# A change to a kernel

A Trainium2 kernel in Tile. Each change is traced through the code before it is run; then its result is given, and at the end why.

## The inputs

From the reference program:

~~~python
D_MODEL = 1024
BATCH = 1
SEQ = 512
DEPTH = 1
D_FF = 2816
HEAD_DIM = 64
NSA_HEADS = 8
NSA_KV_GROUPS = 2
NSA_HPG = NSA_HEADS // NSA_KV_GROUPS
CMP_BLOCK = 32
CMP_STRIDE = 16
CMP_HIDDEN = 256
SEL_BLOCK = 64
SEL_TOP_N = 16
SEL_Q_BLOCK = 64
WINDOW = 512
WIN_Q_BLOCK = 128
FOX_HEADS = 8
FOX_Q_BLOCK = 128
MEM_LEN = 256
MEM_HEADS = 4
MEM_HEAD_DIM = D_MODEL // MEM_HEADS
NUM_BUCKETS = 32
MAX_DISTANCE = 128
RMS_EPS = 1e-6
NEG_INF = -1e30
FORCE_BONUS = 1e4
NSA_Q = NSA_HEADS * HEAD_DIM
NSA_KV = NSA_KV_GROUPS * HEAD_DIM
FOX_W = FOX_HEADS * HEAD_DIM
IN_SPLITS = (NSA_Q, NSA_KV, NSA_KV, NSA_KV, NSA_KV, NSA_KV, NSA_KV, 3 * NSA_HEADS,
             FOX_W, FOX_W, FOX_W, FOX_HEADS, D_MODEL, D_MODEL)
IN_WIDTH = NSA_Q + 6 * NSA_KV + 3 * NSA_HEADS + 3 * FOX_W + FOX_HEADS + 2 * D_MODEL
DEPTH_2 = 2
N_HEADS = 16
N_KV_HEADS = 4
GROUP = N_HEADS // N_KV_HEADS
ATTN_WIDTH = N_HEADS * HEAD_DIM
KV_WIDTH = N_KV_HEADS * HEAD_DIM
WINDOW_2 = 128
BLOCK = 128
def setup_inputs(seed=0):
    out = dict(first_inputs(seed))
    for name, value in second_inputs(seed + 1).items():
        if name != "x":
            out[name + "_2"] = value
    return out
def setup_inputs(seed=0):
    import zlib
    import numpy as np
    out = dict(_drawn_inputs(seed))
    spreads = {}
    factors = {'ffn1_norm': 6.493,
     'mix_norm': 6.283,
     'cmp_pos_k': 5.714,
     'mem_q_norm': 8.0,
     'mem_kv_norm': 8.0,
     'ffn2_norm': 7.308,
     'norm_g_2': 2.905,
     'attn_sinks_2': 8.0}
    for name, (base, spread) in spreads.items():
        noise = np.random.default_rng([zlib.crc32(name.encode()), seed]).standard_normal(out[name].shape)
        drawn = base * np.exp(spread * noise) if base else spread * noise
        out[name] = __import__('jax').numpy.asarray(drawn.astype(out[name].dtype))
    for name, factor in factors.items():
        out[name] = (out[name] * factor).astype(out[name].dtype)
    return out
~~~

## The kernel

This version passes the check below. Parts that the changes do not touch are left out, as marked.

~~~python
import math
from contextlib import ExitStack
import numpy as np
import concourse.bass as bass
import concourse.tile as tile
from concourse import mybir
from concourse._compat import with_exitstack
F32 = mybir.dt.float32
F32R = mybir.dt.float32r
BF16 = mybir.dt.bfloat16
AF = mybir.ActivationFunctionType
OP = mybir.AluOpType
AX = mybir.AxisListType
P = 128
S = 512
DM = 1024
# ... lines 17 to 19 left out
HD = 64
ML = 256
# ... lines 22 to 31 left out
def tile_net(ctx: ExitStack, tc: tile.TileContext, A: dict, out: bass.AP):
# ... lines 33 to 40 left out
    def nm(s):
        uid[0] += 1
        return f"{s}_{uid[0]}"
# ... lines 44 to 51 left out
    def trb():
        return bank("tr")
    def pvb():
        return bank("pv")
    def tmp(dt=F32):
        return tp.tile([P, S], dt, tag="t", bufs=5, name=nm("t"))
    def small(w, tag):
        return tp.tile([P, w], F32, tag=tag, bufs=4, name=nm(tag))
    def copy(o, i, scale=1.0):
        nc.scalar.activation(o, i, AF.Copy, scale=scale)
    def low(o, i, h):
        nc.vector.tensor_sub(o, i, h.bitcast(F32))
    def split(oh, ol, t, scale=None):
        if scale is None:
            copy(oh, t)
            low(ol, t, oh)
        else:
# ... lines 69 to 74 stand in the diff
                         wp.tile([P, DM], F32R, tag="wl", name=nm("wl")))
        for z in range(cuts):
            c = slice(n * z // cuts, n * (z + 1) // cuts)
            nc.sync.dma_start(raw[:, c], src[:, c])
            split(hi[:, c], lo[:, c], raw[:, c])
        return hi, lo
    def three(o, sh, sl, mh, ml, start, stop):
        nc.tensor.matmul(o, sh, mh, start=start, stop=False)
        nc.tensor.matmul(o, sh, ml, start=False, stop=False)
        nc.tensor.matmul(o, sl, mh, start=False, stop=stop)
    def gemm_steps(o, src, kts, mh, ml, m=P, ws=None):
        base = 0
        while base < kts:
            n = min(KD, kts - base)
            hi, lo = ws or weights(src[:, base * m : (base + n) * m], n * m)
            ws = None
            for k in range(n):
                c = slice(k * m, (k + 1) * m)
                three(o, hi[:, c], lo[:, c], mh[base + k], ml[base + k],
                      base + k == 0, base + k == kts - 1)
                yield
            base += n
    def gemm(*args, **kw):
        for _ in gemm_steps(*args, **kw):
            pass
    def advance(steps, n):
        for _ in range(n):
            next(steps)
    class Backlog:
        def __init__(self):
            self.jobs = []
        def add(self, steps, n):
            self.jobs.append([steps, n])
# ... lines 108 to 110 left out
        def fill(self, n):
            while n > 0 and self.jobs:
# ... lines 113 to 117 left out
                if job[1] == 0:
                    for _ in job[0]:
# ... lines 120 to 124 left out
    class Unit:
        def __init__(self, scores, turns, products, needs=()):
            self.scores, self.turns, self.products = scores, turns, products
            self.needs = needs
    def run(units, backlog, tail=6, lag=2, look=2):
        slots = sum(len(u.scores) for u in units) + tail
        at = 0
        starts = []
        for u in units:
            starts.append((at, u))
# ... lines 135 to 137 left out
        slot = 0
        rate = 0.0
        def one_slot(score):
            nonlocal rate
            while starts and starts[0][0] <= slot + look:
                for job in starts.pop(0)[1].needs:
                    backlog.need(job)
            rate += backlog.left() / max(1, slots - slot)
# ... lines 146 to 149 left out
            if turns and turns[0][0] <= slot:
                _, t, p = turns.pop(0)
                t()
                if p:
                    products.append((slot + 1, p))
            backlog.fill(int(rate) - half)
            rate -= int(rate)
            if products and products[0][0] <= slot:
                products.pop(0)[1]()
        for u in units:
            for sc in u.scores:
                one_slot(sc)
                slot += 1
            for t, p in zip(u.turns, u.products):
                turns.append((slot + lag - 1, t, p))
        while turns or products:
            one_slot(None)
            slot += 1
    def square_in(acc, t, first, last=False, scale=1.0):
        n = t.shape[-1]
        if first:
            nc.scalar.activation(acc, t, AF.Square, scale=scale)
        else:
            q = tmp()
            nc.scalar.activation(q[:, :n], t, AF.Square, scale=scale)
# ... lines 175 to 180 left out
    def refined(lg, v, r):
        n = v.shape[-1]
        r0 = tmp()
        nc.scalar.activation(r0[:, :n], lg, AF.Exp, scale=-0.5)
# ... lines 185 to 188 left out
    def pieces(acc):
# ... lines 190 to 192 left out
        split(ah, al, acc)
# ... lines 194 to 213 left out
    def prep_tile(k, t, gain_col, acc):
        split(xh[k], xl[k], t, gain_col)
# ... lines 216 to 228 left out
    def out_project(src, yh, yl, next_tile, scale=None):
        def body(m, t):
            b = mmb()
            gemm(b, src[m], len(yh), yh, yl)
            if scale is not None:
                nc.vector.scalar_tensor_tensor(t, t, scale[0](m), scale[1], op0=OP.mult,
# ... lines 235 to 243 left out
    def token_major_steps(src, col, toks, sh, sl, dst, before=None):
        banks = [pvb() for _ in range(toks // 2)]
        for q in range(2):
            hi, lo = weights(src[q])
            for t in range(toks):
                b = banks[t // 2][:, 256 * (t % 2) : 256 * (t % 2) + 256]
                tk = slice(t * P, (t + 1) * P)
                for k4 in range(4):
                    k = 4 * q + k4
                    c = slice(k4 * 256, k4 * 256 + 256)
# ... lines 254 to 256 left out
                    mm(b, sh[k][:, tk], hi[:, c], start=first, stop=False, skip_group_check=True)
                    mm(b, sh[k][:, tk], lo[:, c], start=False, stop=False, skip_group_check=True)
                    mm(b, sl[k][:, tk], hi[:, c], start=False, stop=last, skip_group_check=True)
                    yield
# ... lines 261 to 266 left out
    def token_major(*args):
        for _ in token_major_steps(*args):
            pass
    def store_v(vt, heads):
        def dst(t, b, col):
            split(vt[:, t, heads[0] : heads[1], 0, :], vt[:, t, heads[0] : heads[1], 1, :],
                  b.rearrange("p (h d) -> p h d", d=HD), col)
        return dst
    def pair_cols(t):
        return t.rearrange("p a d -> p (a d)")
    def ffn(wgu, wd, acc, next_tile, ws=(), aside=None):
        with area("ffn") as fp:
            hh = [fp.tile([P, S], F32R, name=nm("hh")) for _ in range(NF)]
            hl = [fp.tile([P, S], F32R, name=nm("hl")) for _ in range(NF)]
            r = new_rstd()
            def up_gate(f, pg, pu):
# ... lines 283 to 287 left out
                split(hh[f], hl[f], h)
            extra = aside(fp) if aside else iter(())
            for f in range(NF):
# ... lines 291 to 299 left out
                for _ in steps:
# ... lines 301 to 304 left out
                    held = f, pg, pu
                else:
                    up_gate(f, pg, pu)
            def body(m, t):
                pd = mmb()
                gemm(pd, wd[m], NF, hh, hl)
                u = tmp()
                nc.vector.scalar_tensor_tensor(u, pd, 0.5, r, op0=OP.mult, op1=OP.mult)
                nc.vector.tensor_add(t, t, u)
            return residual(body, next_tile)
    def causal_unit(pp, qk, e, bias, diag, coef, v, first, last, open_acc, close_acc, needs=()):
        rows = slice(64 * e, 64 * e + 64)
        st = {}
        def score(i):
            def go():
                if i == 0:
# ... lines 321 to 333 stand in the diff
                nc.vector.tensor_tensor_reduce(
                    out=sc[:, :n], in0=b[:, :n], in1=bias(i), op0=OP.add, op1=OP.min,
                    scale=-1.0, scalar=3e38, accum_out=nmx[:, i : i + 1])
                w = pr[:, OFF[i] : OFF[i] + n]
                nc.scalar.activation(w, sc[:, :n], AF.Exp, scale=-1.0,
                                     bias=nmx[:, i : i + 1], accum_out=sm[:, i : i + 1])
                if i % 2:
                    g = slice(i - 1, i + 1)
                    nc.vector.reciprocal(sm[:, g], sm[:, g])
                    if coef is not None:
                        nc.vector.tensor_mul(sm[:, g], sm[:, g], coef[:, g])
                    for z in (i - 1, i):
                        w = pr[:, OFF[z] : OFF[z] + P * (z + 1)]
                        nc.gpsimd.tensor_scalar(w, w, sm[:, z : z + 1], 1.0, op0=OP.mult,
                                                op1=OP.mult)
            return go
        def turn(j):
            def go():
# ... lines 352 to 359 left out
                split(ph[:, :n], pl[:, :n], b[:, :n])
# ... lines 361 to 373 left out
        return Unit([score(i) for i in n4], [turn(j) for j in n4], [product(j) for j in n4], needs)
# ... lines 375 to 384 left out
    def fold(acc_b, o, e):
        t = tmp()
        copy(t[0:64, :], acc_b[64:128, :])
        nc.vector.tensor_add(o[64 * e : 64 * e + 64, :], acc_b[0:64, :], t[0:64, :])
    def bias_rows(fp):
# ... lines 390 to 394 left out
        yield
# ... lines 396 to 404 left out
    def forget(gf, bfc):
# ... lines 406 to 409 left out
        nc.scalar.activation(ab[0:8, :], ab[0:8, :], AF.Exp, scale=-1.0)
# ... lines 411 to 425 left out
        st = cp.tile([P, DM], F32, name=nm("st"))
# ... lines 427 to 439 left out
    def compress_steps(mp, sh, sl, which, kch, kcl, vcb, tails):
        b = mmb()
        for q in range(4):
            hi, lo = weights(A["cw1"][which, q])
            for k in range(4):
                kt = 4 * q + k
                c = slice(64 * (kt % 8), 64 * (kt % 8) + 64)
                d = slice(256 * k, 256 * k + 256)
                three(b[0:64, :256], sh[kt // 8][:, c], sl[kt // 8][:, c], hi[:, d], lo[:, d],
                      kt == 0, kt == 15)
                if kt % 2:
                    yield
        u = mp.tile([64, 256], F32, name=nm("u"))
        cub = tmp()[0:64, :256]
        copy(u, b[0:64, :256])
        nc.vector.tensor_mul(cub, u, u)
        nc.vector.tensor_scalar(cub, cub, 0.044715, 1.0, op0=OP.mult, op1=OP.add)
        nc.vector.tensor_mul(cub, cub, u)
        nc.scalar.activation(cub, cub, AF.Tanh, scale=math.sqrt(2.0 / math.pi))
        nc.vector.scalar_tensor_tensor(u, cub, 1.0, u, op0=OP.add, op1=OP.mult)
        def tail():
            bt = trb()
            for k in range(2):
                nc.tensor.transpose(bt[:, 64 * k : 64 * k + 64], u[0:64, P * k : P * (k + 1)],
                                    ident[0:64, 0:64])
            hT = tmp()
            nc.vector.tensor_scalar(hT[:, :P], bt[:, :P], 0.5, None, op0=OP.mult)
            w2 = tmp()
            b2 = trb()
            if which == 0:
                nc.sync.dma_start(w2[:, :256], A["cw2k"])
                for k in range(2):
                    nc.tensor.matmul(b2[:, :64], w2[:, P * k : P * (k + 1)],
# ... lines 473 to 479 stand in the diff
                    nc.tensor.matmul(b2[0:64, :64], hT[:, 64 * k : 64 * k + 64],
                                     w2[:, 64 * k : 64 * k + 64], start=k == 0, stop=k == 1)
                for g in range(2):
                    rw = slice(32 * g, 32 * g + 32)
                    split(vcb[rw, g, 0, :], vcb[rw, g, 1, :], b2[rw, :64])
        tails.append(tail)
    def mixer(acc, rep, next_tile, aside):
        with area("mix") as mp:
            ofh = [mp.tile([P, S], F32R, tag=f"of{k}", name=nm("ofh")) for k in range(4)]
            ofl = [mp.tile([P, S], F32R, tag=f"of{4 + k}", name=nm("ofl")) for k in range(4)]
            spare = [[[(tp if t == "xs" else mp).tile([P, S], F32R, tag=t, bufs=3 if t == "xs" else 1,
                                                      name=nm("st")) for t in z] for z in w]
# ... lines 492 to 498 stand in the diff
            vcb = mp.tile([64, 2, 2, HD], F32R, name="vcb")
            nc.vector.memset(vcb.bitcast(F32), 0.0)
            valid = mp.tile([P, NQ], F32, name="valid")
            nc.sync.dma_start(valid, A["c_valid"])
            bfc = mp.tile([8, 1], F32, name="bfc")
            nc.sync.dma_start(bfc, A["bforget"])
# ... lines 505 to 511 stand in the diff
                if scale is None:
# ... lines 513 to 519 stand in the diff
                nc.vector.tensor_mul(t, b, r)
                nc.scalar.activation(t, t, AF.Tanh, scale=0.5)
            def up_steps(t, src, oh, ol):
                b = mmb()
                yield from gemm_steps(b, src, 4, oh, ol)
                nc.vector.scalar_tensor_tensor(t, t, 1.0, b, op0=OP.add, op1=OP.mult)
            def once(go):
                go()
                yield
            def each(steps):
                for _ in steps:
                    pass
            log = Backlog()
            with area("fox") as fp:
                vf = fp.tile([P, NQ, 8, 2, HD], F32R, name="vf")
                with area("cmp") as cp:
                    bb = []
                    for which in range(2):
                        bb.append(mmb())
# ... lines 539 to 542 left out
                        each(steps)
# ... lines 544 to 549 left out
                    each(steps)
                    cdram = forget(gf, bfc)
                    sts = []
                    for which in range(2):
                        t = tmp()
                        nc.vector.tensor_mul(t, bb[which], r)
                        sts.append(blocks(cp, t, which))
                    bt = trb()
                    for i in range(NQ):
                        nc.tensor.transpose(bt[:, 32 * i : 32 * i + 32],
                                            gf[0:32, P * i : P * (i + 1)], ident[0:32, 0:32])
                    nc.scalar.activation(gates, bt[:, :P].rearrange("p (i c) -> p i c", c=32),
                                         AF.Tanh, scale=0.5)
                    nc.vector.tensor_scalar(gates, gates, 0.5, 0.5, op0=OP.mult, op1=OP.add)
                    each(token_major_steps(A["mvf"][1], rcol, NQ, xh, xl, store_v(vf, (4, 8))))
                    for st, (sh, sl) in zip(sts, spare):
                        for z in range(2):
                            t = st[:, S * z : S * z + S]
                            tc.keep_in_program_order(nc.scalar.activation(sh[z], t, AF.Copy))
                            low(sl[z], t, sh[z])
                with area("foxq") as xp, area("att") as ap:
                    units = []
# ... lines 572 to 580 stand in the diff
                                    h = 2 * p + e
# ... lines 582 to 589 stand in the diff
                            each(later(0, 0, qk))
                            each(later(0, 1, qk))
                            needs = ()
                            tails = []
                            for which in range(2):
                                log.add(compress_steps(mp, *spare[which], which, kch, kcl, vcb,
                                                       tails), KD)
                        else:
                            needs = [log.add(later(p, z, qk), KD) for z in range(2)]
                        units += fox_units(p, xp, ap, qk, vf, ofh, ofl, needs)
                        if 0 < p < 3:
                            log.add(once(lambda: tails.pop(0)()), 1)
                        if p == 3:
                            for m in range(5):
                                log.add(gate_steps(24 + m, yf[m]), KD)
                    log.fill(4)
                    run(units, log)
            with area("nsa") as np_, area("att") as ap:
# ... lines 608 to 614 stand in the diff
                    sgs.append(mp.tile([P, S], F32, tag=f"of{m}", name=nm("sg")))
                    yield from gate_steps(16 + m, sgs[m])
                side = ([(gate_steps(24 + m, yf[m]), KD) for m in range(5, KD)]
                        + [(up_steps(yf[m], A["upf"][m], ofh, ofl), 4) for m in range(KD)]
                        + [(side_steps(m), KD) for m in range(KD)])
                units = []
# ... lines 621 to 634 stand in the diff
                        while log.left() < 36 * p - 20:
                            log.add(*side.pop(0))
                        needs = (log.add(query_steps(p, st), KD),)
                    units += nsa_units(np_, ap, p, st, ks, vsw, kch, kcl, vcb, gates, valid, on[p],
                                       needs)
                for a in side[:-1]:
                    log.add(*a)
                run(units, log)
                log.add(*side[-1])
                log.fill(1000)
            with area("gate") as gp:
                onh = [gp.tile([P, S], F32R, name=nm("onh")) for _ in range(4)]
                onl = [gp.tile([P, S], F32R, name=nm("onl")) for _ in range(4)]
                yh = [gp.tile([P, S], F32R, name=nm("yh")) for _ in range(KD)]
                yl = [gp.tile([P, S], F32R, name=nm("yl")) for _ in range(KD)]
                for k in range(4):
                    split(onh[k], onl[k], on[k])
                for m in range(KD):
                    sg = sgs[m]
                    each(up_steps(sg, A["upn"][m], onh, onl))
                    nc.vector.tensor_add(sg, sg, yf[m])
                    split(yh[m], yl[m], sg, 0.5)
                def step(m, t, a):
                    next_tile(m, t, a)
                    if m:
                        next(aside)
                return out_project(A["mout"], yh, yl, step)
    def fox_units(p, xp, ap, qk, vf, ofh, ofl, needs):
        res = {}
        units = []
        for e in range(2):
            h = 2 * p + e
            def close(acc_b, e=e):
                if e == 0:
                    res["o"] = xp.tile([P, S], F32, tag="o", bufs=1, name=nm("o"))
                fold(acc_b, res["o"], e)
# ... lines 671 to 677 stand in the diff
        return units
    def nsa_bias(np_, p, rep, st):
        tb = []
        bc = np_.tile([P, NQ, 2, 32], F32, tag="bc", bufs=2, name=nm("bc"))
        nc.gpsimd.memset(bc, NEG)
        for e in range(2):
            t = np_.tile([P, S], F32, tag=f"tb{e}", bufs=2, name=nm("tb"))
            row = rep[4 * e + p, 0:1, 127 : 127 + S]
            nc.sync.dma_start(t, bass.AP(tensor=row.tensor, offset=row.offset,
                                         ap=[[639, P], [1, S]]))
            tb.append(t)
            for i in range(NQ):
                n = 8 * i + 7
                s0 = 415 - P * i
                nc.gpsimd.tensor_copy(bc[:, i, e, :n], t[:, s0 : s0 + 16 * (n - 1) + 1 : 16])
        st["tb"], st["bc"] = tb, bc
    def nsa_units(np_, ap, p, st, ks, vsw, kch, kcl, vcb, gates, valid, o, needs):
        def score(half):
# ... lines 696 to 703 stand in the diff
                pc = st["pc"] = np_.tile([P, 8, 32], F32, tag="pc", bufs=2, name=nm("pc"))
                b = trb()
                for i in range(NQ):
                    nc.tensor.transpose(b[:, 64 * i : 64 * i + 64],
                                        st["s"][0:64, P * i : P * (i + 1)], ident[0:64, 0:64])
                nc.vector.tensor_add(pc, b[:, :256].rearrange("p (a c) -> p a c", c=32),
                                     st["bc"].rearrange("p i e c -> p (i e) c"))
                cmx = small(8, "cmx")
                nc.vector.tensor_reduce(out=cmx, in_=pc, axis=AX.X, op=OP.max)
                nc.vector.tensor_sub(pc, pc, cmx.unsqueeze(2).to_broadcast([P, 8, 32]))
                nc.scalar.activation(pc, pc, AF.Exp)
                csm = small(8, "csm")
                nc.vector.tensor_reduce(out=csm, in_=pc, axis=AX.X, op=OP.add)
                nc.vector.reciprocal(csm, csm)
                c3 = csm.rearrange("p (i e) -> p i e", e=2)
                nc.vector.tensor_mul(c3, c3, valid.unsqueeze(2).to_broadcast([P, NQ, 2]))
                for z in range(2):
# ... lines 721 to 723 left out
        def turn():
            pc = st["pc"]
            bt = trb()
            for i in range(NQ):
                nc.tensor.transpose(bt[0:64, P * i : P * (i + 1)],
                                    pc[:, 2 * i : 2 * i + 2, :].rearrange("p e c -> p (e c)"),
                                    ident)
            pch = np_.tile([64, S], F32R, tag="pch", bufs=1, name=nm("pch"))
            pcl = np_.tile([64, S], F32R, tag="pcl", bufs=1, name=nm("pcl"))
            split(pch, pcl, bt[0:64, :])
            st["ph"] = pch, pcl
        units = [Unit([score(0), score(1)], [turn], [None], needs)]
        for e in range(2):
            h = 4 * e + p
            def lead(acc_b, e=e):
                vc = pair_cols(vcb[:, e])
                nc.tensor.matmul(acc_b, vc, st["ph"][0], start=True, stop=False)
                nc.tensor.matmul(acc_b, vc, st["ph"][1], start=False, stop=False)
# ... lines 742 to 748 stand in the diff
                    (lambda acc_b, e=e: fold(acc_b, o, e)) if br == 1 else None))
        return units
    def mem_tokens(late):
        kp = late.enter_context(area("memkv", "right"))
        mh = [kp.tile([P, ML], F32R, name=nm("mh")) for _ in range(KD)]
        ml = [kp.tile([P, ML], F32R, name=nm("ml")) for _ in range(KD)]
        macc = new_acc()[:, :ML]
        for k in range(KD):
            mt = tmp()[:, :ML]
            nc.sync.dma_start(mt, A["memT"][P * k : P * (k + 1), :])
            split(mh[k], ml[k], mt, gcol("memkv", k))
            square_in(macc, mt, k == 0)
            if k % 2:
                yield
        mp = pieces(macc)
        yield
        mr = kp.tile([P, ML], F32, name="mr")
        rstd(mp, mr)
        yield
        mcol = kp.tile([P, 2], F32, name="mcol")
        columns(mr, mcol, 2)
        yield
        yield mh, ml, mr, mcol
    def mem_attention(acc, mem, late, next_tile):
        mh, ml, mr, mcol = mem
        with area("mem") as mp:
            kh = [mp.tile([P, ML], F32R, name=nm("kh")) for _ in range(KD)]
            kl = [mp.tile([P, ML], F32R, name=nm("kl")) for _ in range(KD)]
            vh = [mp.tile([P, DM], F32R, name=nm("vh")) for _ in range(2)]
            vl = [mp.tile([P, DM], F32R, name=nm("vl")) for _ in range(2)]
            for m in range(KD):
# ... lines 780 to 784 left out
                split(kh[m], kl[m], t[:, :ML])
            for cb in range(4):
                def dst(t, b, col):
                    c = slice(256 * cb, 256 * cb + 256)
                    split(vh[t][:, c], vl[t][:, c], b, col)
                token_major(A["mv"][cb], mcol, 2, mh, ml, dst)
            late.close()
            with area("memq") as mq:
                oh = [mq.tile([P, S], F32R, name=nm("oh")) for _ in range(KD)]
                ol = [mq.tile([P, S], F32R, name=nm("ol")) for _ in range(KD)]
                r = new_rstd()
                log = Backlog()
                def query_steps(h, k, qk, mid=None):
                    hi, lo = (mq.tile([P, S], F32R, tag=f"q{k}{z}", bufs=2, name=nm("q"))
                              for z in range(2))
                    qk[k] = hi, lo
                    b = mmb()
                    steps = gemm_steps(b, A["mq"][2 * h + k], KD, xh, xl)
                    if mid:
                        for _ in range(4):
                            next(steps)
                            yield
                        mid()
                    yield from steps
                    t = tmp()
                    nc.vector.tensor_mul(t, b, r)
                    split(hi, lo, t)
                units = []
                for h in range(4):
                    qk = {}
                    needs = []
                    for k in range(2):
                        steps = query_steps(h, k, qk,
                                            (lambda: rstd(acc, r)) if h + k == 0 else None)
                        if h == 0:
                            for _ in steps:
                                pass
                        else:
                            needs.append(log.add(steps, KD))
                    units.append(mem_unit(mq, h, qk, kh, kl, vh, vl, oh, ol, needs))
                run(units, log, tail=0, look=1)
                return out_project(A["mo"], oh, ol, next_tile)
    def mem_unit(mp, h, qk, kh, kl, vh, vl, oh, ol, needs):
        st = {}
        def score(i2):
            def go():
# ... lines 831 to 836 left out
                for z in range(2):
                    i = 2 * i2 + z
                    c = slice(P * i, P * (i + 1))
                    d = slice(ML * z, ML * z + ML)
                    for k in range(2):
                        three(b[:, d], qk[k][0][:, c], qk[k][1][:, c], kh[2 * h + k], kl[2 * h + k],
                              k == 0, k == 1)
                g = slice(2 * i2, 2 * i2 + 2)
# ... lines 845 to 857 left out
        def turn(j):
            def go():
# ... lines 860 to 865 left out
                split(ph, pl, b)
                st[j] = ph, pl
            return go
        def product(j):
            def go():
                if j == 0:
                    return
                for k in range(2):
                    c = slice((2 * h + k) * P, (2 * h + k + 1) * P)
                    b = pvb()
                    for z in range(2):
                        three(b, vh[z][:, c], vl[z][:, c], *st[z], z == 0, z == 1)
                    split(oh[2 * h + k], ol[2 * h + k], b)
            return go
        return Unit([score(0), score(1)], [turn(0), turn(1)], [product(0), product(1)], needs)
    def attn2(acc1, accg, next_tile):
        with area("swa") as mp:
            yh = [mp.tile([P, S], F32R, name=nm("yh")) for _ in range(KD)]
            yl = [mp.tile([P, S], F32R, name=nm("yl")) for _ in range(KD)]
            band = mp.tile([P, 256], F32, name="band")
            nc.sync.dma_start(band, A["c_band"])
            nsk = mp.tile([P, 16], F32, name="nsk")
            nc.sync.dma_start(nsk, A["sinks"].broadcast_to([P, 16]))
            nc.vector.tensor_scalar(nsk, nsk, -1.0, None, op0=OP.mult)
            rcol = mp.tile([P, 4], F32, name="rcol2")
            bk = []
            r1 = new_rstd()
            r = new_rstd()
            for t2 in range(2):
                bk.append(mmb())
                steps = gemm_steps(bk[t2], A["ain"][8 + t2], KD, xh, xl)
                if t2 == 1:
                    advance(steps, 4)
                    rstd(acc1, r1)
                for _ in steps:
                    pass
            bq = total(accg)
            v = tmp()
            nc.vector.scalar_tensor_tensor(v, bq, 1.0 / DM, r1, op0=OP.mult, op1=OP.mult)
            nc.vector.tensor_mul(v, v, r1)
            nc.vector.tensor_scalar(v, v, EPS, None, op0=OP.add)
            rstd_from(v, r)
# ... lines 908 to 930 stand in the diff
                z = mp.tile([P, S], F32, tag="z", bufs=4, name=nm("z"))
                nc.vector.tensor_mul(z, b, r)
                th = tmp()
                nc.scalar.activation(th, z, AF.Tanh, scale=0.5)
                nc.vector.scalar_tensor_tensor(z, th, 1.0, z, op0=OP.add, op1=OP.mult)
                st["z"] = z
                combine(m, st)
            def combine(m, st):
                if "z" in st and "o" in st:
                    z = st["z"]
                    nc.gpsimd.tensor_mul(z, st["o"], z)
                    split(yh[m], yl[m], z, 0.5)
            units = []
            late = []
            for m in range(KD):
                t2, j4 = divmod(m, 4)
                st = {}
                steps = query_steps(m, st)
                if m == 0:
                    for _ in steps:
                        pass
                    token_major(A["av"], rcol, NQ, xh, xl, store_v(vt, (0, 4)),
                                lambda: columns(r, rcol, NQ))
                    needs = ()
                else:
                    needs = (log.add(steps, KD),)
                for e in range(2):
                    kv = 2 * t2 + e
                    hq = kv * 4 + j4
                    def close(acc_b, e=e, m=m, st=st):
                        if e == 0:
                            st["t"] = mp.tile([P, S], F32, tag="o", bufs=4, name=nm("o"))
                        fold(acc_b, st["t"], e)
# ... lines 964 to 970 stand in the diff
                if m > 1:
                    log.add(gated_steps(*late.pop(0)), KD)
            for a in late:
                log.add(gated_steps(*a), KD)
            run(units, log, tail=4, look=1)
# ... lines 976 to 982 stand in the diff
            def go():
                if i2 == 0:
                    st["p"] = mp.tile([P, NQ, 256], F32, tag="pr", bufs=2, name=nm("pr"))
# ... lines 986 to 992 stand in the diff
                    lo = 0 if i else P
# ... lines 994 to 1001 stand in the diff
                    d = slice(256 * z + lo, 256 * z + 256)
                    sc = mp.tile([P, 256], F32, tag="S2", bufs=3, name=nm("S2"))
                    nc.vector.tensor_tensor_reduce(
                        out=sc[:, lo:], in0=b[:, d], in1=band[:, lo:], op0=OP.add, op1=OP.min,
                        scale=-1.0, scalar=nsk, accum_out=nmx[:, i : i + 1])
                    nc.scalar.activation(pr[:, i, lo:], sc[:, lo:], AF.Exp, scale=-1.0,
                                         bias=nmx[:, i : i + 1], accum_out=sm[:, i : i + 1])
                g = slice(2 * i2, 2 * i2 + 2)
                es = small(2, "es")
                nc.vector.tensor_scalar(es, nmx[:, g], nsk, None, op0=OP.subtract)
                nc.scalar.activation(es, es, AF.Exp)
                nc.vector.tensor_add(sm[:, g], sm[:, g], es)
                nc.vector.reciprocal(sm[:, g], sm[:, g])
                for z in range(2):
                    i = 2 * i2 + z
                    lo = 0 if i else P
                    nc.gpsimd.tensor_scalar(pr[:, i, lo:], pr[:, i, lo:], sm[:, i : i + 1], 1.0,
                                            op0=OP.mult, op1=OP.mult)
            return go
        def turn(j2):
            def go():
# ... lines 1023 to 1033 left out
                split(ph[:, :n], pl[:, :n], b[:, :n])
                st[j2] = ph, pl
            return go
        def product(j2):
            def go():
# ... lines 1039 to 1049 left out
                if j2 == 1:
                    close(acc_b)
            return go
        return Unit([score(0), score(1)], [turn(0), turn(1)], [product(0), product(1)], needs)
    def pool_layer(acc):
        with area("pool") as mp:
            yh = [mp.tile([P, S], F32R, name=nm("yh")) for _ in range(KD)]
            yl = [mp.tile([P, S], F32R, name=nm("yl")) for _ in range(KD)]
# ... lines 1058 to 1065 left out
    def windows(up, g, r, rc, acc, yh, yl, ws):
# ... lines 1067 to 1071 left out
        for k in range(2):
            bb.append(mmb())
# ... lines 1074 to 1077 left out
            for _ in steps:
                pass
        for k in range(2):
# ... lines 1081 to 1095 left out
            ph.append(up.tile([P, S], F32R, tag=f"ph{k}", bufs=2, name=nm("ph")))
            pl.append(up.tile([P, S], F32R, tag=f"pl{k}", bufs=2, name=nm("pl")))
            split(ph[k], pl[k], p)
        for k in range(2):
# ... lines 1100 to 1104 left out
            zt.append(z)
        hi, lo = weights(A["pmix"][g], 512)
        if g == 3:
            ws += [weights(A["pout"][m]) for m in range(3)]
        for m in range(2):
            b = pvb()
            for k in range(2):
                c = slice((2 * m + k) * P, (2 * m + k + 1) * P)
                three(b, hi[:, c], lo[:, c], ph[k], pl[k], k == 0, k == 1)
# ... lines 1114 to 1116 left out
            split(yh[2 * g + m], yl[2 * g + m], t)
    def final(yh, yl, ws):
        with area("out") as op:
            for m in range(3, KD):
                ws.append(weights(A["pout"][m], out=(op.tile([P, DM], F32R, name=nm("oh")),
# ... lines 1122 to 1124 left out
            def scaled(hf, r, xg, t7=None):
                tk = slice(256 * hf, 256 * hf + 256)
# ... lines 1127 to 1137 left out
            for hf in range(2):
                tk = slice(256 * hf, 256 * hf + 256)
# ... lines 1140 to 1143 left out
                if hf == 0:
                    lead = [(mmb()[:, :256], m) for m in range(2)]
                    lead = [(b, gemm_steps(b, A["pout"][m], KD, *ys, ws=ws[m])) for b, m in lead]
                    for _, steps in lead:
                        advance(steps, KD - 2)
                for m in range(KD):
# ... lines 1150 to 1160 left out
                    for _ in steps:
# ... lines 1162 to 1169 left out
                    if m % 2 == 0:
                        xg.append(op.tile([P, 2, 256], F32, tag=f"xg{m // 2}", bufs=1 + (m < 4),
                                          name=nm("xg")))
                    copy(xg[m // 2][:, m % 2, :], t, gcol("final2", m))
# ... lines 1174 to 1180 left out
            nc.scalar.activation(lg, sb, AF.Ln, scale=1.0 / DM, bias=eps)
# ... lines 1182 to 1197 left out
    copy(ones_r, ones)
# ... lines 1199 to 1201 left out
    with area("x0") as xp0:
        x0 = [xp0.tile([P, S], F32, name=f"x0{k}") for k in range(KD)]
        def token_tile(k):
            nc.sync.dma_start(x0[k], A["xT"][P * k : P * (k + 1), :])
            split(xh[k], xl[k], x0[k], gcol("ffn1", k))
        token_tile(0)
        ws.append(weights(A["f1gu"][0, 0], cuts=2))
        for k in range(1, KD):
            token_tile(k)
        ws.append(weights(A["f1gu"][0, 1], cuts=2))
# ... lines 1212 to 1231 left out
    def prep_two(m, t, a):
        if m == 0:
            accg.append(new_acc())
        split(xh[m], xl[m], t, gains[:, c0 + m : c0 + m + 1])
# ... lines 1236 to 1264 left out
    row = np.where(dist >= 0, _bucket(dist), 32)
# ... lines 1266 to 1270 left out
def _layout(a):
# ... lines 1272 to 1282 left out
    pair = np.concatenate([np.arange(h * HD, (h + 1) * HD)
                           for p in range(4) for h in (p, 4 + p)])
    cols = [w[:, 1304:1816], w[:, 1816:2328], w[:, 512:640], w[:, 640:768], w[:, 768:896],
            w[:, 1024:1152], w[:, 0:512][:, pair], w[:, 2848:3872], w[:, 3872:4896]]
# ... lines 1287 to 1294 left out
    for n in ("cmp_pos_k", "cmp_pos_v"):
        q = a[n][0].reshape(16, 2, HD).transpose(2, 1, 0)
        pos.append(np.concatenate([q, q], axis=0))
# ... lines 1298 to 1304 left out
    d["upn"] = _tiles(a["w_up_nsa"][0][pair])
# ... lines 1306 to 1326 left out
def kernel(**inputs):
    import concourse.bacc as bacc
    from concourse.bass_utils import run_bass_kernel_spmd
# ... lines 1330 to 1342 left out
~~~

## The check

Each version is built for the chip and then run in the instruction-level simulator with its race detector on. The run must end, and the outputs must be finite and agree with the reference within bounds. A version can fail by a data race, a semaphore race, a deadlock, NaN or inf, wrong values, a read of memory that it has not written, or a refusal by the build. The simulator fills memory that was never written with NaN and refuses most reads of bytes that still belong to an earlier tile. Tile gives a tile its slot at its first write; tiles of one tag take their slots in the order in which the code first writes them, while other ready work may be reordered; a deadlock over slots is found when the kernel is built.

## Change 1, to the kernel above

~~~diff
--- before.py
+++ after.py
@@ -69,6 +69,17 @@
             copy(oh, t, scale)
             nc.vector.scalar_tensor_tensor(ol, t, scale, oh.bitcast(F32),
                                            op0=OP.mult, op1=OP.subtract)
+    def stacked(pair, t):
+        for e in range(2):
+            rows, other = slice(64 * e, 64 * e + 64), slice(64 - 64 * e, 128 - 64 * e)
+            copy(pair[e][rows, :], t[rows, :])
+            low(pair[e][other, :], t[rows, :], pair[e][rows, :])
+    def doubled(pair, lo, t):
+        for e in range(2):
+            rows, other = slice(64 * e, 64 * e + 64), slice(64 - 64 * e, 128 - 64 * e)
+            copy(pair[e][rows, :], t[rows, :])
+            copy(pair[e][other, :], t[rows, :])
+            low(lo[rows, :], t[rows, :], pair[e][rows, :])
     def weights(src, n=DM, out=None, cuts=1):
         raw = wp.tile([P, DM], F32, tag="wr", name=nm("wr"))
         hi, lo = out or (wp.tile([P, DM], F32R, tag="wh", name=nm("wh")),
@@ -321,13 +332,13 @@
                     st["p"] = pp.tile([P, 1280], F32, tag="P", bufs=2, name=nm("P"))
                     st["nmx"] = small(4, "nmx")
                     st["sm"] = small(4, "sm")
-                qh, ql, kh, kl = qk()
+                q, kd, kl = qk()
                 pr, nmx, sm = st["p"], st["nmx"], st["sm"]
                 n = P * (i + 1)
                 b = scb()
                 c = slice(P * i, P * (i + 1))
-                three(b[:, :n], qh[rows, c], ql[rows, c], kh[rows, :n], kl[rows, :n],
-                      True, not diag)
+                nc.tensor.matmul(b[:, :n], q[:, c], kd[:, :n], start=True, stop=False)
+                nc.tensor.matmul(b[:, :n], q[rows, c], kl[rows, :n], start=False, stop=not diag)
                 if diag:
                     nc.tensor.matmul(b[:, P * i : n], ident_bf, cmask_bf, start=False, stop=True)
                 sc = pp.tile([P, S], F32, tag="S", bufs=2, name=nm("S"))
@@ -473,7 +484,9 @@
                                      hT[:, 64 * k : 64 * k + 64], start=k == 0, stop=k == 1)
                 for g in range(2):
                     rw = slice(64 * g, 64 * g + 64)
-                    split(kch[rw, g, :], kcl[rw, g, :], b2[rw, 32 * g : 32 * g + 32])
+                    c = slice(32 * g, 32 * g + 32)
+                    copy(kch[:, g, g, :], b2[:, c])
+                    low(kcl[rw, g, :], b2[rw, c], kch[rw, g, g, :])
             else:
                 nc.sync.dma_start(w2[:, :P], A["cw2v"])
                 for k in range(2):
@@ -492,7 +505,7 @@
                      for w in ((("on0", "on1"), ("on2", "on3")), (("yf5", "yf6"), ("yf7", "xs")))]
             yf = [mp.tile([P, S], F32, tag=f"yf{k}", name=nm("yf")) for k in range(5)]
             on = []
-            kch = mp.tile([P, 2, 32], F32R, name="kch")
+            kch = mp.tile([P, 2, 2, 32], F32R, name="kch")
             kcl = mp.tile([P, 2, 32], F32R, name="kcl")
             nc.vector.memset(kch.bitcast(F32), 0.0)
             nc.vector.memset(kcl.bitcast(F32), 0.0)
@@ -505,7 +518,7 @@
             rcol = mp.tile([P, 4], F32, name="rcol")
             gates = mp.tile([P, NQ, 32], F32, name="gates")
             r = new_rstd()
-            def project_steps(slot, scale, hi, lo):
+            def project_steps(slot, scale, form, *out):
                 b = mmb()
                 yield from gemm_steps(b, A["mfm"][slot], KD, xh, xl)
                 t = tmp()
@@ -513,7 +526,7 @@
                     nc.vector.tensor_mul(t, b, r)
                 else:
                     nc.vector.scalar_tensor_tensor(t, b, scale, r, op0=OP.mult, op1=OP.mult)
-                split(hi, lo, t)
+                form(*out, t)
             def gate_steps(slot, t):
                 b = mmb()
                 yield from gemm_steps(b, A["mfm"][slot], KD, xh, xl)
@@ -572,9 +585,9 @@
                     for p in range(4):
                         qk = {}
                         def fox_steps(p, z, qk):
-                            for a in range(2):
-                                qk[2 * z + a] = xp.tile([P, S], F32R, tag=f"qk{2 * z + a}",
-                                                        bufs=2, name=nm("qk"))
+                            names = ("d0", "d1", "kl") if z else ("q0", "q1")
+                            for a in names:
+                                qk[a] = xp.tile([P, S], F32R, tag=a, bufs=2, name=nm(a))
                             if z == 0:
                                 for e in range(2):
                                     cb = xp.tile([P, S], F32, tag=f"cb{e}", bufs=1, name=nm("cb"))
@@ -582,8 +595,10 @@
                                     nc.sync.dma_start(
                                         cb, cdram[h : h + 1, :].broadcast_to([P, S]))
                                     qk["cb", e] = cb
-                            return project_steps(4 * z + p, None if z else 0.125, qk[2 * z],
-                                                 qk[2 * z + 1])
+                            pair = [qk[a] for a in names[:2]]
+                            if z:
+                                return project_steps(4 + p, None, doubled, pair, qk["kl"])
+                            return project_steps(p, 0.125, stacked, pair)
                         def later(p, z, qk):
                             yield from fox_steps(p, z, qk)
                         if p == 0:
@@ -608,7 +623,7 @@
                 on += [mp.tile([P, S], F32, tag=f"on{k}", name=nm("on")) for k in range(4)]
                 yf += [mp.tile([P, S], F32, tag=f"yf{k}", name=nm("yf")) for k in range(5, KD)]
                 vsw = np_.tile([P, NQ, 4, 2, HD], F32R, name="vsw")
-                ks = [[np_.tile([P, S], F32R, name=nm("ks")) for _ in range(2)]
+                ks = [[np_.tile([P, S], F32R, name=nm("ks")) for _ in range(3)]
                       for _ in range(2)]
                 sgs = []
                 def side_steps(m):
@@ -621,14 +636,14 @@
                 for p in range(4):
                     st = {}
                     def query_steps(p, st):
-                        for z in ("qh", "ql"):
-                            st[z] = np_.tile([P, S], F32R, tag=z, bufs=2, name=nm(z))
+                        st["q"] = [np_.tile([P, S], F32R, tag=z, bufs=2, name=nm(z))
+                                   for z in ("q0", "q1")]
                         nsa_bias(np_, p, rep, st)
-                        yield from project_steps(12 + p, 0.125, st["qh"], st["ql"])
+                        yield from project_steps(12 + p, 0.125, stacked, st["q"])
                     if p == 0:
                         each(query_steps(0, st))
-                        each(project_steps(10, None, *ks[0]))
-                        each(project_steps(11, None, *ks[1]))
+                        for br in range(2):
+                            each(project_steps(10 + br, None, doubled, ks[br][:2], ks[br][2]))
                         each(token_major_steps(A["mvsw"], rcol, NQ, xh, xl, store_v(vsw, (0, 4))))
                         needs = ()
                     else:
@@ -671,7 +686,7 @@
                 if e == 1:
                     split(ofh[p], ofl[p], res["o"])
             units.append(causal_unit(
-                ap, lambda: [qk[z] for z in range(4)], e,
+                ap, lambda e=e: (qk[f"q{e}"], qk[f"d{e}"], qk["kl"]), e,
                 lambda i, e=e: qk["cb", e][:, : P * (i + 1)], True, None,
                 lambda j, h=h: pair_cols(vf[:, j, h]), True, True, Accumulator(), close,
                 needs if e == 0 else ()))
@@ -696,8 +711,12 @@
             def go():
                 if half == 0:
                     b = scb()
-                    three(b[0:64, :], kch.rearrange("p e c -> p (e c)"),
-                          kcl.rearrange("p e c -> p (e c)"), st["qh"], st["ql"], True, True)
+                    for e in range(2):
+                        rows = slice(64 * e, 64 * e + 64)
+                        nc.tensor.matmul(b[0:64, :], pair_cols(kch[:, e]), st["q"][e],
+                                         start=e == 0, stop=False)
+                        nc.tensor.matmul(b[0:64, :], pair_cols(kcl[rows]), st["q"][e][rows, :],
+                                         start=False, stop=e == 1)
                     st["s"] = tmp()
                     copy(st["s"][0:64, :], b[0:64, :])
                     return
@@ -742,7 +761,7 @@
             acc = Accumulator(lead)
             for br in range(2):
                 units.append(causal_unit(
-                    ap, lambda br=br: (st["qh"], st["ql"], *ks[br]), e,
+                    ap, lambda br=br, e=e: (st["q"][e], ks[br][e], ks[br][2]), e,
                     lambda i, e=e: st["tb"][e][:, 384 - P * i :], False,
                     gates[:, :, 8 + 8 * (br + 1) + h],
                     lambda j, br=br, e=e: pair_cols(vsw[:, j, 2 * br + e]), False, br == 1, acc,
@@ -908,23 +927,21 @@
             nc.vector.tensor_mul(r, r, r1)
             ks = []
             for t2 in range(2):
-                kh = mp.tile([P, S], F32R, name=nm("kh"))
-                kl = mp.tile([P, S], F32R, name=nm("kl"))
+                kt = [mp.tile([P, S], F32R, name=nm("kt")) for _ in range(3)]
                 t = tmp()
                 nc.vector.tensor_mul(t, bk[t2], r)
-                split(kh, kl, t)
-                ks.append((kh, kl))
+                doubled(kt[:2], kt[2], t)
+                ks.append(kt)
             vt = mp.tile([P, NQ, 4, 2, HD], F32R, name="vt2")
             log = Backlog()
             def query_steps(m, st):
-                qh, ql = (mp.tile([P, S], F32R, tag=f"q{z}", bufs=2, name=nm("q"))
-                          for z in range(2))
-                st["q"] = qh, ql
+                st["q"] = [mp.tile([P, S], F32R, tag=f"q{z}", bufs=2, name=nm("q"))
+                           for z in range(2)]
                 b = trb() if m == 0 else mmb()
                 yield from gemm_steps(b, A["ain"][m], KD, xh, xl)
                 t = tmp()
                 nc.vector.scalar_tensor_tensor(t, b, 0.125, r, op0=OP.mult, op1=OP.mult)
-                split(qh, ql, t)
+                stacked(st["q"], t)
             def gated_steps(m, st):
                 b = mmb()
                 yield from gemm_steps(b, A["ain"][10 + m], KD, xh, xl)
@@ -964,7 +981,7 @@
                         if e == 1:
                             st["o"] = st["t"]
                             combine(m, st)
-                    units.append(swa_unit(mp, st, *ks[t2], e, band, nsk[:, hq : hq + 1],
+                    units.append(swa_unit(mp, st, ks[t2][e], ks[t2][2], e, band, nsk[:, hq : hq + 1],
                                           lambda j, kv=kv: pair_cols(vt[:, j, kv]), close,
                                           needs if e == 0 else ()))
                 late.append((m, st))
@@ -976,7 +993,7 @@
             log.fill(1000)
             return out_project(A["aout"], yh, yl, next_tile,
                                (lambda m: gcol("final", m), r1))
-    def swa_unit(mp, qs, kh, kl, e, band, nsk, v, close, needs):
+    def swa_unit(mp, qs, kd, kl, e, band, nsk, v, close, needs):
         rows = slice(64 * e, 64 * e + 64)
         st = {}
         def score(i2):
@@ -986,7 +1003,7 @@
                     st["nmx"] = small(4, "nmx")
                     st["sm"] = small(4, "sm")
                 pr, nmx, sm = st["p"], st["nmx"], st["sm"]
-                qh, ql = qs["q"]
+                q = qs["q"][e]
                 b = scb()
                 for z in range(2):
                     i = 2 * i2 + z
@@ -994,8 +1011,8 @@
                     c = slice(P * i, P * (i + 1))
                     ks = slice(P * (i - 1) + lo, P * (i + 1))
                     d = slice(256 * z + lo, 256 * z + 256)
-                    three(b[:, d], qh[rows, c], ql[rows, c], kh[rows, ks], kl[rows, ks],
-                          True, True)
+                    nc.tensor.matmul(b[:, d], q[:, c], kd[:, ks], start=True, stop=False)
+                    nc.tensor.matmul(b[:, d], q[rows, c], kl[rows, ks], start=False, stop=True)
                 for z in range(2):
                     i = 2 * i2 + z
                     lo = 0 if i else P
~~~

### Trace

1. The hunks in order.
- `stacked`/`doubled`: new splitters; ScalarE copies and VectorE subtracts, some writing the opposite 64-partition half.
- `causal_unit`: three K=64 matmuls become one K=128 plus one K=64, bank `scb()`.
- `compress_steps` tail: `kch` written on 128 partitions from `b2`; `kcl` per half.
- `kch` grows to `[P, 2, 2, 32]`.
- `project_steps` takes `form`.
- `fox_steps`: tags `q0,q1,d0,d1,kl`, five at `bufs=2` instead of four.
- NSA `ks`: three tiles per branch; `st["q"]` tags `q0,q1`; callers and lambdas follow.
- NSA compressed score: four matmuls into `b[0:64, :]`.
- `attn2`/`swa_unit`: `kt` three tiles, `stacked` queries, two matmuls per block.

2. Contents of the new tiles. For e=0, `rows`=0:64, `other`=slice(64,128). For e=1, `rows`=64:128, `other`=slice(0,64). `stacked` gives `pair[0]` = [hi0; lo0] and `pair[1]` = [lo1; hi1]. `doubled` gives `pair[e]` = hi of head e in both halves, and `lo[rows]` = lo of head e. Every partition of every tile is written, so no unwritten bytes remain for the K=128 reads.

3. Are the new splitter operands legal? `low(pair[e][other, :], t[rows, :], pair[e][rows, :])` has two SBUF inputs, both starting at 64e; only the output moves, to 64 or 0. The Trainium skill (VectorE: DVE Perf Modes) says the back end compares the start partitions of the SBUF inputs and refuses with NCC_IBIR297 when they differ; here they are equal. The same page's hang needs two inputs in different quadrants, which these lack. `copy(pair[e][other, :], t[rows, :])` is a one-input 64-partition ScalarE shift between quadrant-aligned starts, the form of `copy(t[0:64, :], acc_b[64:128, :])` and of the shifted output `o[64 * e : ...]` in `fold`. `low` reads `h.bitcast(F32)` after the `copy` that wrote it, on a tile Tile tracks.

4. Causal score arithmetic. First matmul, e=0: sum over 128 partitions of [qh0; ql0]·[kh0; kh0] = qh·kh + ql·kh. Second: `q[rows, c]` = qh0 at 0:64 with `kl[rows, :n]` = kl0, giving qh·kl. For e=1: [ql1; qh1]·[kh1; kh1], then partitions 64:128 give qh1·kl1. These are the three terms of `three`. Shapes: i=0, c=0:128, n=128; i=1, n=256; i=3, c=384:512, n=512, one bank. Both operands of each matmul share a start partition. Flags: `start=True` once, `stop=not diag`, and the mask matmul ends the group as before. The lambdas bind `e=e`, so `qk[f"q{e}"]`, `qk[f"d{e}"]`, `ks[br][e]` and `ks[br][2]` select the right head.

5. Do two row tiles write one bank at once? For e=1 in `causal_unit` the bank receives a full-array K=128 matmul, then a K=64 matmul at row 64. The Trainium skill (PSUM — Partial Sum Buffer) names the collision for writes from different row tiles of one tiling mode, which can run concurrently. Here the K=64 matmul's rows lie inside the rows of the K=128 matmul before it, so they are not disjoint tiles. In the compressed score the order is K=128, K=64 at row 0, K=128, K=64 at row 64: the two half-height matmuls are separated by a full-height one that overlaps both. In `swa_unit` all half-height matmuls of one bank use the same `rows`. The printed code holds no pair of adjacent disjoint row tiles; how the detector classes mixed tile sizes is not stated, and this stays a residual risk.

6. `kch` and `kcl`. Both are zeroed by `memset`. For g=0, `copy(kch[:, 0, 0, :], b2[:, 0:32])`; for g=1, `kch[:, 1, 1, :]` from `b2[:, 32:64]`. The matmul writes `b2[:, :64]` on all 128 partitions, so the read is of written PSUM. The old code read group 1 from `b2[64:128, 32:64]` and group 0 from `b2[0:64, 0:32]`, while the 64 columns are the blocks of group 0 then group 1, all multiplied by the same `w2` columns. With one weight serving both groups, the old reads require the 64 head dimensions to appear twice across the 128 columns of each `w2` chunk, so `b2[0:64, c]` equals `b2[64:128, c]`. The layout line for `cw2k` is left out; the duplication is inferred from the old reads and the 256-wide `w2[:, :256]` (2 chunks × 128). `low(kcl[rw, g, :], b2[rw, c], kch[rw, g, g, :])` has one PSUM input and one SBUF input on `rw`, width 32 each, which is legal.

7. Compressed score. `pair_cols(kch[:, e])` is [128, 64], nonzero only in columns 32e:32e+32. Against `st["q"][e]` ([128, 512]) it yields qh·kh + ql·kh in output rows 32e:32e+32 and adds zero to the others. `pair_cols(kcl[rows])` is [64, 64], nonzero in block e on those partitions, against `st["q"][e][rows, :]` = qh_e, adding qh·kl. `start=e == 0` holds on the first matmul only and `stop=e == 1` on the last only; all four cover the same 64 × 512 region, so the written bits are set for the three accumulating ones. The output rows match the old layout (e c), which the later transposes expect.

8. `swa_unit`. i=0: lo=128, ks=0:128, d=128:256. i=1: ks=0:256, d=256:512. i=3: ks=256:512, d=256:512. Widths match `d`. The group for z=0 finishes before z=1's `start=True` clears the bank's bits, and the Trainium skill (TensorE: Matmul & The Clock Gate) states that matmuls start and end in program order. Data of z=0 stays readable. The call passes `ks[t2][e], ks[t2][2]` into `kd, kl`, as the signature expects.

9. Slots. Each fox tag keeps `bufs=2` and one tile per p, with the lifetime of the old `qk0..qk3`: written in the projection for p, last read in p's scores. `kl` is read by both heads, as old `qk3` was. `q0` is now released after head 0, earlier than before. `t` from `tmp()` is read by 4 or 6 instructions in immediate succession with no further `tmp()` between, so tag `t` needs no more slots. PSUM calls are unchanged. No new slot cycle appears.

10. Space, at 2048 bytes per `[P, S]` tile. Fox: one more tag × 2 = 4096 bytes. NSA: 6 tiles instead of 4, 4096 bytes. `attn2`: 4096 bytes. `kch`: 256 to 512 bytes. The pool sizes in the left-out lines prevent forming a total, and the aliasing of `spare` onto `on`/`yf` tags shows the mixer is arranged to save space, so an overflow is possible but not shown.

11. Weighing. No certain fault came out of the printed lines: the arithmetic equals the old three-term product, every new tile is fully written, flags are well formed. The possible faults, by order of meeting: a build refusal for about 4.3 KiB more SBUF in the mixer, then a bank conflict report for mixed-height matmuls, then wrong values if `cw2k` were not duplicated. The riskiest new access is `copy(kch[:, g, g, :], b2[:, c])`, closed by the matmul into `b2[:, :64]` on all partitions and the old half-wise reads. The version is expected to pass.

Verdict before the run: it passes the check (chance of passing: 66 in 100).

### Result

The version failed with a data race.

~~~text
PsumBankConflict: PSUM bank conflict (core 0): PE WRITE(sc_841_4612) and the earlier PE WRITE(sc_841_4612) both use PSUM bank 4, partitions 0-31, and nothing orders them: the earlier instruction is PE instruction #2720 and engine PE is only synchronized with PE instructions through #2598. PSUM collision: two Tensor Engine matmuls from different row tiles (stationary operands at SBUF partitions 0 and 64, tiling mode 64x128) write the same PSUM bank quadrant (partitions 0-63 and 0-63) without ordering. The PE array runs different row tiles of one tiling mode concurrently; on trn2 this is NRT error 1004 (PSUM_COLLISION) at 4 or more fp32 columns per matmul and silently wrong sums at 1-2 columns.
Prior Instruction I-4614 :  PE Matmult out=[dt.float32@sc_841_4612_set:[[512, 64], [1, 512]]] in=[dt.float32r@q0_813_4363_set:[[512, 64], [1, 512]], dt.float32r@kcl_2563_set:[[64, 64], [1, 64]]] start_tensor_calc=False stop_tensor_calc=False tile_size=(64, 64) tile_position=(0, 0) 
Current Instruction I-4616 :  PE Matmult out=[dt.float32@sc_841_4612_set:[[512, 64], [1, 512]]] in=[dt.float32r@q1_814_4364_set+32768:[[512, 64], [1, 512]], dt.float32r@kcl_2563_set+4096:[[64, 64], [1, 64]]] start_tensor_calc=False stop_tensor_calc=True tile_size=(64, 64) tile_position=(64, 0)  update:S[PE_49]+=4
~~~

## Trying a fix

The message sets I-4614, PE instruction #2720, tile position (0, 0), against I-4616 at (64, 0). Both are 64x64, write sc_841_4612 in bank 4, and read kcl_2563 with q0_813 and q1_814. They are the two turns of `pair_cols(kcl[rows])` in the compressed score: `rows` is 0:64 for e=0 and 64:128 for e=1, one output `b[0:64, :]`. The K=128 `kch` matmul between them supplies no order; PE is synchronized only through #2598. Step 5 wrongly let it separate them. A repair can keep both row tiles out of one bank. Full-height `kcl` matmuls do so, but `q[e]` holds the low part in its other half, so each head needs its own zero-padded `kcl` block. `causal_unit` and `swa_unit` keep one `rows` per bank and need no mend.

~~~diff
--- before.py
+++ after.py
@@ -487,5 +487,5 @@
                     c = slice(32 * g, 32 * g + 32)
                     copy(kch[:, g, g, :], b2[:, c])
-                    low(kcl[rw, g, :], b2[rw, c], kch[rw, g, g, :])
+                    low(kcl[rw, g, g, :], b2[rw, c], kch[rw, g, g, :])
             else:
                 nc.sync.dma_start(w2[:, :P], A["cw2v"])
@@ -507,5 +507,5 @@
             on = []
             kch = mp.tile([P, 2, 2, 32], F32R, name="kch")
-            kcl = mp.tile([P, 2, 32], F32R, name="kcl")
+            kcl = mp.tile([P, 2, 2, 32], F32R, name="kcl")
             nc.vector.memset(kch.bitcast(F32), 0.0)
             nc.vector.memset(kcl.bitcast(F32), 0.0)
@@ -713,8 +713,7 @@
                     b = scb()
                     for e in range(2):
-                        rows = slice(64 * e, 64 * e + 64)
                         nc.tensor.matmul(b[0:64, :], pair_cols(kch[:, e]), st["q"][e],
                                          start=e == 0, stop=False)
-                        nc.tensor.matmul(b[0:64, :], pair_cols(kcl[rows]), st["q"][e][rows, :],
+                        nc.tensor.matmul(b[0:64, :], pair_cols(kcl[:, e]), st["q"][e],
                                          start=False, stop=e == 1)
                     st["s"] = tmp()
~~~

All four compressed-score matmuls now span 128 rows, so queue order covers their shared bank. `kcl[:, e]` is nonzero only on rows of head e and columns 32e:32e+32; the low half of `q[e]` meets zeros from the `memset`, leaving qh·kl unchanged. `kcl` grows from 256 to 512 bytes per partition, small beside what the build already accepted. The hidden risks are a later fault in NSA or `attn2`, never reached before, and likely duplication in `cw2k`; a pass is more likely. Chance of passing: 85 in 100.

The patched version passed the check.

The pass confirms that full-height `kcl` products clear the conflict, and that values stay within bounds with the zero-padded blocks; the patched version was not run on a chip. It cures the fault: no write from row 64 meets one from row 0 in this bank. It gives up the half-height form of two matmuls and 256 bytes per partition. The pass leaves the layout of `cw2k`, in left-out lines, inferred. The printed code shows no other place to mend.

## Why change 1 failed

The rule comes from the message and agrees with the page that step 5 cites: different row tiles of one tiling mode must not write one bank quadrant without synchronization. Tile gives two TensorE accesses to one bank of one tile queue order only, which does not cover this case. Before the change, `three(b[0:64, :], ...)` used all 128 partitions in every product, so the bank saw a single row tile.

On a chip, overlapping writes of this width raise error 1004. Whether the full-height matmul in between would prevent the overlap there is not shown (not run).

The trace in hindsight. Step 5 listed the right sequence and then dismissed it: "the two half-height matmuls are separated by a full-height one that overlaps both." It took an intervening TensorE instruction for order between the two row tiles, and so searched only for a "pair of adjacent disjoint row tiles". The page it cited asks software to synchronize different row tiles on one bank.

The printed loop was enough to see it: one `b = scb()` stands outside `for e in range(2)`, and no other engine touches the bank between the two turns.

Step 11 put the residual risk on "mixed-height matmuls", the wrong pair: the patched version keeps those in `causal_unit` and `swa_unit`, where one group uses one `rows`. It also keeps the added SBUF and `copy(kch[:, g, g, :], b2[:, c])`, so neither was a fault for this check. Of the deciding steps, 4, 7 and 8 hold.

To carry over. When a change slices matmul operands to fewer than 128 partitions, list for each PSUM bank the start partitions of the stationary operands of all such matmuls that write it. Two different row tiles of one tiling mode on the same bank quadrant need a real wait or an explicit drain, or separate banks, or must be replaced by matmuls of one row tile, as the patch does; another matmul issued between them does not count as a wait.
